# A change to a kernel

A Trainium2 kernel in Tile. Each change is traced through the code before it is run; then its result is given, and at the end why.

## The inputs

From the reference program:

~~~python
D_MODEL = 2048
BATCH = 1
SEQ = 256
DEPTH = 1
GRID_W = 64
CTX_LEN = 256
N_MOD = 9
D_FF = 5504
A_HEADS = 8
A_HEAD_DIM = 128
A_DIM = A_HEADS * A_HEAD_DIM
A_CHUNK = 128
ROWS_PER_CHUNK = A_CHUNK // GRID_W
SSD_HEADS = 16
SSD_HEAD_DIM = 64
SSD_DIM = SSD_HEADS * SSD_HEAD_DIM
SSD_GROUPS = 2
SSD_HPG = SSD_HEADS // SSD_GROUPS
SSD_STATE = 128
SSD_CHUNK = 128
CONV_W = 5
XBC_DIM = SSD_DIM + 2 * SSD_GROUPS * SSD_STATE
MIX_DIM = A_DIM + SSD_DIM
IN_COLS = 2 * A_DIM + SSD_DIM + XBC_DIM + 2 * SSD_HEADS
EPS = 1e-6
kernel_name = 'hybrid_gmlp_ssd_macaron_prefix_block'
_first_inputs = setup_inputs
_narrow_inputs = setup_inputs
~~~

The reference program's inputs, by name, type and shape:

~~~text
x: float32 [1, 256, 2048]
c: float32 [1, 2048]
ctx: float32 [1, 256, 2048]
c_ctx: float32 [2048]
w_mod: float32 [1, 2048, 18432]
b_mod: float32 [1, 18432]
norm_ffn1: float32 [1, 2048]
ffn1_w_gate: float32 [1, 2048, 5504]
ffn1_w_up: float32 [1, 2048, 5504]
ffn1_w_down: float32 [1, 5504, 2048]
norm_mix: float32 [1, 2048]
w_in: float32 [1, 2048, 4640]
conv_w: float32 [1, 5, 1536]
conv_b: float32 [1, 1536]
dt_bias: float32 [1, 2, 16]
a_log: float32 [1, 2, 16]
d_skip: float32 [1, 16]
ssd_norm_g: float32 [1, 1024]
gmlp_norm_g: float32 [1, 1024]
gmlp_norm_b: float32 [1, 1024]
gmlp_w_s: float32 [1, 8, 128, 128]
gmlp_b_s: float32 [1, 8, 128]
w_out: float32 [1, 2048, 2048]
norm_ffn2: float32 [1, 2048]
ffn2_w_gate: float32 [1, 2048, 5504]
ffn2_w_up: float32 [1, 2048, 5504]
ffn2_w_down: float32 [1, 5504, 2048]
norm_final: float32 [2048]
~~~

## The kernel

This version passes the check below. Parts that the changes do not touch are left out, as marked.

~~~python
from collections import deque
from contextlib import ExitStack
import concourse.bass as bass
import concourse.tile as tile
from concourse import mybir
from concourse.masks import make_identity
from concourse._compat import with_exitstack
F32 = mybir.dt.float32
F32R = mybir.dt.float32r
AF = mybir.ActivationFunctionType
ALU = mybir.AluOpType
PSUM = bass.MemoryType.PSUM
P = 128
D = 2048
KT = D // P
KP = KT // 2
DFF = 5504
FT = DFF // P
TX = 256
T = 512
A_DIM = 1024
SSD = 1024
NH = 16
EPS = 1e-6
O1 = 2048
O2 = 3072
O3 = 4608
NSLOT = 70
EARLY = 10
@with_exitstack
def tile_block(ctx: ExitStack, tc: tile.TileContext, a, out: bass.AP):
    nc = tc.nc
    cp = ctx.enter_context(tc.tile_pool(name="cp", bufs=1))
    sp = ctx.enter_context(tc.tile_pool(name="sp", bufs=NSLOT))
    rp = ctx.enter_context(tc.tile_pool(name="rp", bufs=7))
    wp = ctx.enter_context(tc.tile_pool(name="wp", bufs=3))
    gp = ctx.enter_context(tc.tile_pool(name="gp", bufs=4, space=PSUM))
    dp = ctx.enter_context(tc.tile_pool(name="dp", bufs=2, space=PSUM))
    mp = ctx.enter_context(tc.tile_pool(name="mp", bufs=2, space=PSUM))
    count = [0]
    def uid(s):
        count[0] += 1
        return f"{s}_{count[0]}"
    def slot(shape, dt=F32, n="s"):
        return sp.tile(shape, dt, tag="slot", name=uid(n))
    def const(shape, n, dt=F32):
        return cp.tile(shape, dt, tag=n, name=n)
    def small(t, src):
        nc.gpsimd.dma_start(t, src)
    def raw(shape, src):
        t = rp.tile(shape, F32, tag="raw", name=uid("raw"))
        nc.sync.dma_start(t, src)
        return t
    def split(src, shape):
        hi = wp.tile(shape, F32R, tag="hi", name=uid("hi"))
        lo = wp.tile(shape, F32R, tag="lo", name=uid("lo"))
        a = nc.scalar.copy(hi, src)
        b = nc.vector.tensor_tensor(lo, src, hi.bitcast(F32), op=ALU.subtract)
        if pinned[0]:
            pinned[0] -= 1
            tc.keep_in_program_order(a)
            tc.keep_in_program_order(b)
        return hi, lo
    pinned = [0]
    def loaded(shape, src):
        return lambda: split(raw(shape, src), shape)
    def loaded1(w, k0, nk, c0, n):
        def f():
            return parts_of(raw([P, nk, n], krows(w, k0, nk, c0, n)), nk, n)
        return f
    def parts_of(wr, nk, n):
        res = []
        for i in range(nk):
            h, l = slot([P, n], F32R, n="wh"), slot([P, n], F32R, n="wl")
            nc.scalar.copy(h, wr[:, i, :])
            nc.vector.tensor_tensor(l, wr[:, i, :], h.bitcast(F32), op=ALU.subtract)
            res.append((h, l))
        return res
    def bank():
        return gp.tile([P, 512], F32, tag="gu", name=uid("gu"))
    def dbank():
        return dp.tile([P, 512], F32, tag="dn", name=uid("dn"))
    def mbank():
        return mp.tile([P, 512], F32, tag="mi", name=uid("mi"))
    def mm3(ps, w, x, first, last):
        wh, wl = w
        xh, xl = x
        nc.tensor.matmul(ps, lhsT=wh, rhs=xh, start=first, stop=False)
        nc.tensor.matmul(ps, lhsT=wh, rhs=xl, start=False, stop=False)
        nc.tensor.matmul(ps, lhsT=wl, rhs=xh, start=False, stop=last)
    def krows(w, k0, nk, c0, n):
        return w[k0 * P:(k0 + nk) * P, c0:c0 + n].rearrange("(k p) n -> p k n", p=P)
    tt = nc.vector.tensor_tensor
    stt = nc.vector.scalar_tensor_tensor
    ts = nc.vector.tensor_scalar
    act = nc.scalar.activation
    ptt = nc.gpsimd.tensor_tensor
    bias_bc = const([P, 32], "bias_bc")
    small(bias_bc, a["dt_bias"].rearrange("o d h -> o (d h)").partition_broadcast(P))
    alog_bc = const([P, 32], "alog_bc")
    small(alog_bc, a["a_log"].rearrange("o d h -> o (d h)").partition_broadcast(P))
    dsk = const([P, NH], "dsk")
    small(dsk, a["d_skip"].partition_broadcast(P))
    cv = const([P, 2, KT], "cv")
    nc.sync.dma_start(cv[:, 0, :], a["c"].rearrange("b (p j) -> (b p) j", j=KT))
    nc.sync.dma_start(cv[:, 1, :], a["c_ctx"].rearrange("(p j) -> p j", j=KT))
    v1 = slot([P, P], n="v1")
    v2 = slot([P, P], n="v2")
    v3 = slot([P, P], n="v3")
    off = {}
    n1 = 0
    vectors = []
    for n, k in (("norm_ffn1", 16), ("norm_mix", 16), ("norm_ffn2", 16), ("conv_b", 12)):
        vectors.append((v1[n1:n1 + k, :], a[n].rearrange("o (r q) -> (o r) q", q=P)))
        off[n] = n1
        n1 += k
    vectors.append((v1[n1:n1 + 8, :], a["gmlp_b_s"].rearrange("o h q -> (o h) q")))
    off["gmlp_b_s"] = n1
    n1 += 8
    vectors.append((v2[0:60, :], a["conv_w"].rearrange("o w (r q) -> (o w r) q", q=P)))
    bm = a["b_mod"].rearrange("o (r q) -> (o r) q", q=P)
    vectors.append((v2[60:76, :], bm[128:144, :]))
    vectors.append((v3, bm[0:128, :]))
    xin = {}
    for q in range(4):
        for i in range(4):
            t = slot([P, 512], n="xin")
            src = (a["x"] if i < 2 else a["ctx"])[0]
            nc.sync.dma_start(t, src[(i % 2) * P:(i % 2 + 1) * P, q * 512:(q + 1) * 512])
            xin[i, q] = t
            if q and vectors and i % 2:
                nc.sync.dma_start(*vectors.pop(0))
    for dst, src in vectors:
        nc.sync.dma_start(dst, src)
    ident = const([P, P], "ident")
    make_identity(nc, ident)
    ones = const([P, P], "ones")
    nc.gpsimd.memset(ones, 1.0)
    sc = const([P, KT, 32], "sc")
    nc.gpsimd.memset(sc, 0.0)
    act(sc[:, :, 0:2].rearrange("p j v -> p v j"), cv, AF.Silu)
    def mask(n, step, mult, op):
        m = const([P, P], n)
        nc.gpsimd.affine_select(
            out=m, in_=ones, compare_op=op, fill=0.0, base=0,
            pattern=[[step, P]], channel_multiplier=mult,
        )
        return m
    LE = mask("LE", 1, -1, ALU.is_ge)
    LT = mask("LT", 1, -1, ALU.is_gt)
    GE = mask("GE", -1, 1, ALU.is_ge)
    GT = mask("GT", -1, 1, ALU.is_gt)
    tasks = []
    side = deque()
    credit = [0.0]
    def add(load, mm, steps=0, budget=0.0):
        tasks.append([load, mm, [], steps, budget])
    def then(f):
        tasks[-1][2].append(f)
    def work(budget):
        credit[0] = min(credit[0], 3.0) + budget
        while side and credit[0] > 0:
            cost, f = side.popleft()
            credit[0] -= cost
            f()
    def staged(items, lag=1):
        for t in range(len(items) + lag * (max(len(i) for i in items) - 1)):
            for j in range(len(items)):
                if j <= t and (t - j) % lag == 0 and (t - j) // lag < len(items[j]):
                    side.append(items[j][(t - j) // lag])
    def run():
        ready = deque()
        n = 0
        for t in range(len(tasks)):
            while n < len(tasks) and n <= t + 2:
                ready.append(tasks[n][0] and tasks[n][0]())
                n += 1
            load, mm, after, steps, budget = tasks[t]
            mm(ready.popleft())
            for f in after:
                f()
            step(steps)
            work(budget)
    XT = [slot([P, 2, TX], n="xt") for _ in range(KP)]
    XC = [slot([P, 2, TX], n="xc") for _ in range(KP)]
    def xpair(kp, v):
        return (XT if v == 0 else XC)[kp]
    def xcol(k, v):
        return xpair(k // 2, v)[:, k % 2, :]
    def rstd(r, src, n):
        ts(r, src, 1.0 / n, EPS, op0=ALU.mult, op1=ALU.add)
        act(r, r, AF.Sqrt)
        nc.vector.reciprocal(r, r)
    root_of_one = const([P, 1], "root_of_one")
    def root_table():
        tc.keep_in_program_order(act(root_of_one, ones[:, 0:1], AF.Sqrt))
    def rstd_rows(sums, nt):
        st = {}
        def total():
            ps = mbank()
            for j, pieces in enumerate(sums()):
                for i, x in enumerate(pieces):
                    nc.tensor.matmul(ps[:, j:j + 1], lhsT=x, rhs=ones[:, 0:1], start=(i == 0), stop=(i == len(pieces) - 1))
            st["ps"] = ps
        def root():
            r = slot([P, nt], n="r")
            rstd(r, st["ps"][:, 0:nt], D)
            dg = st["dg"] = slot([P, nt, P], n="dg")
            tt(dg, ident.unsqueeze(1).broadcast_to([P, nt, P]), r.unsqueeze(2).broadcast_to([P, nt, P]), op=ALU.mult)
        def spread():
            ps = mbank()
            nc.tensor.matmul(ps[:, 0:nt * P], lhsT=ones, rhs=st["dg"], start=True, stop=True)
            R = st["R"] = slot([P, nt * P], n="R")
            nc.scalar.copy(R, ps[:, 0:nt * P])
        return st, [(0.0, total), (1.0, root), (0.0, spread)]
    acc = []
    for kp in range(KP):
        for v in range(2):
            ps = bank()
            for k in range(2):
                for i in range(2):
                    kx = 2 * kp + k
                    nc.tensor.transpose(ps[:, k * TX + i * P:k * TX + (i + 1) * P],
                                        xin[2 * v + i, kx // 4][:, (kx % 4) * P:(kx % 4 + 1) * P], ident)
            x = xpair(kp, v)
            (nc.vector.tensor_copy if kp % 2 == 0 or v == 0 else nc.scalar.copy)(x, ps.rearrange("p (k t) -> p k t", k=2))
            sq = slot([P, 2, TX], n="sq")
            act(sq, x, AF.Square)
            if kp == 0:
                acc.append(sq)
            else:
                (ptt if v else tt)(acc[v], acc[v], sq, op=ALU.add)
    hh, hl = [], []
    def h_new():
        hh.clear()
        hl.clear()
        for _ in range(KT):
            hh.append(slot([P, T], F32R, n="hh"))
            hl.append(slot([P, T], F32R, n="hl"))
    def modulated(kp, vs, R, G, S, mul):
        st = {}
        a0, a1 = vs[0] * TX, (vs[-1] + 1) * TX
        def scale():
            for v in vs:
                st[v] = slot([P, 2, TX], n="xr")
                mul(st[v], xpair(kp, v), R(v).unsqueeze(1).broadcast_to([P, 2, TX]), op=ALU.mult)
        def affine():
            for i in range(2):
                k = 2 * kp + i
                t = st["t", i] = slot([P, a1 - a0], n="t")
                for v in vs:
                    act(t[:, v * TX - a0:(v + 1) * TX - a0], st[v][:, i, :], AF.Identity, scale=G(k, v), bias=S(k, v))
        def parts():
            for i in range(2):
                k = 2 * kp + i
                t, h = st["t", i], hh[k][:, a0:a1]
                nc.vector.tensor_copy(h, t)
                tt(hl[k][:, a0:a1], t, h.bitcast(F32), op=ALU.subtract)
        return [(0.0, scale), (0.1, affine), (1.06 * len(vs), parts)]
    vt = const([P, 272], "vt")
    def small_turn():
        vps = mbank()
        nc.tensor.transpose(vps[:, 0:n1], v1[0:n1, :], ident[0:n1, 0:n1])
        nc.tensor.transpose(vps[:, 128:204], v2[0:76, :], ident[0:76, 0:76])
        nc.tensor.transpose(vps[:, 256:384], v3, ident)
        nc.vector.tensor_copy(vt[:, 0:n1], vps[:, 0:n1])
        nc.vector.tensor_copy(vt[:, n1:n1 + 76], vps[:, 128:204])
        nc.vector.tensor_copy(vt[:, n1 + 76:], vps[:, 256:384])
    def vec(n, j, k=1):
        return vt[:, off[n] + j:off[n] + j + k]
    def convw(w, j):
        return vt[:, n1 + w * 12 + j:n1 + w * 12 + j + 1]
    def bmod(part, t, n):
        s = part * KT + t
        s = n1 + 76 + s if s < 128 else n1 + 60 + s - 128
        return vt[:, s:s + n]
    wmod = a["w_mod"][0].rearrange("(p j) n -> p j n", j=KT)
    MOD = [const([P, KT, 2 if p_ < 5 else 1], f"mod{p_}") for p_ in range(9)]
    def mod_load(part, tp, j0):
        n0 = part * D + tp * 256
        return wmod[:, j0:j0 + 4, n0:n0 + 256]
    def gemv(ps, w, j0, pin=None):
        for i in range(4):
            mm = nc.tensor.matmul(
                ps[32 * i:32 * i + 32, :], lhsT=sc[:, j0 + i, :], rhs=w(i),
                start=(j0 == 0), stop=(j0 == KT - 4),
            )
            if pin:
                pin(mm)
    def mod_take(ps, parts):
        st = {}
        def copy():
            st["m"] = slot([P, 512], n="m")
            nc.vector.tensor_copy(st["m"], ps)
        def turn():
            pt = mbank()
            for i in range(4):
                nc.tensor.transpose(pt[:, i * P:(i + 1) * P], st["m"][:, i * P:(i + 1) * P], ident)
            for i, (part, tp) in enumerate(parts):
                dst = MOD[part][:, 2 * tp:2 * tp + 2, :]
                nc.vector.tensor_reduce(
                    out=dst,
                    in_=pt[:, i * 256:(i + 1) * 256].rearrange("p (t g w) -> p t w g", g=4, w=32)[:, :, 0:2, :],
                    axis=mybir.AxisListType.X, op=ALU.add,
                )
                tt(dst, dst, bmod(part, 2 * tp, 2).unsqueeze(2).broadcast_to([P, 2, 2]), op=ALU.add)
        return copy, turn
    def scale_of(part, n, k0=0, k1=KT):
        m = MOD[part][:, k0:k1, :]
        stt(m, m, 1.0, vec(n, k0, k1 - k0).unsqueeze(2).broadcast_to([P, k1 - k0, m.shape[2]]),
            op0=ALU.add, op1=ALU.mult)
    def column(part):
        return lambda k, v: MOD[part][:, k, v:v + 1]
    def background():
        late = deque()
        for tp in range(0, KP, 2):
            ps = mbank()
            parts = ((2, tp), (2, tp + 1))
            for i in range(2):
                for j0 in range(0, KT, 4):
                    w = raw([P, 4, 256], mod_load(2, tp + i, j0))
                    gemv(ps[:, i * 256:(i + 1) * 256], lambda x: w[:, x, :], j0)
                    if late:
                        late.popleft()()
                    yield
            copy, turn = mod_take(ps, parts)
            copy()
            late.append(turn)
        late.popleft()()
        ts(MOD[2], MOD[2], 0.5, None, op0=ALU.mult)
        def close(accs, dst, bias):
            st = {}
            def total():
                ps = mbank()
                for g in range(4):
                    nc.tensor.matmul(ps[32 * g:32 * g + 32, :], lhsT=ones[:, 0:32], rhs=accs[g], start=True, stop=True)
                st["m"] = slot([P, 512], n="m")
                nc.scalar.copy(st["m"], ps)
            def turn():
                pt = mbank()
                for i in range(4):
                    nc.tensor.transpose(pt[:, i * P:(i + 1) * P], st["m"][:, i * P:(i + 1) * P], ident)
                tt(dst, pt.rearrange("p (t g w) -> p g t w", g=4, w=32)[:, :, :, 0], bias, op=ALU.add)
            return total, turn
        for p_ in (3, 4, 6, 7, 5, 8):
            nv = 2 if p_ < 5 else 1
            for q0 in range(0, 4, 4 // nv):
                accs = []
                for q in range(q0, q0 + 4 // nv):
                    acc = [slot([P, 512], n="macc") for _ in range(nv)]
                    accs += acc
                    n0 = p_ * D + q * 512
                    for j0 in range(0, KT, 2):
                        w = raw([P, 2, 512], wmod[:, j0:j0 + 2, n0:n0 + 512])
                        for i in range(2):
                            for v in range(nv):
                                s = sc[:, j0 + i, v:v + 1]
                                if j0 + i == 0:
                                    ts(acc[v], w[:, 0, :], s, None, op0=ALU.mult)
                                else:
                                    stt(acc[v], w[:, i, :], s, acc[v], op0=ALU.mult, op1=ALU.add)
                        if late:
                            late.popleft()()
                        yield
                if nv == 1:
                    dst = MOD[p_][:, :, 0].rearrange("p (g t) -> p g t", g=4)
                    bias = bmod(p_, 0, KT).rearrange("p (g t) -> p g t", g=4)
                else:
                    dst = MOD[p_][:, 4 * q0:4 * q0 + 8, :].rearrange("p (c t) v -> p c v t", c=2)
                    bias = bmod(p_, 4 * q0, 8).rearrange("p (c t) -> p c t", c=2).unsqueeze(2).broadcast_to([P, 2, 2, 4])
                    dst, bias = dst, bias
                late.extend(close(accs, dst, bias))
        while late:
            late.popleft()()
        ts(MOD[8], MOD[8], 0.5, None, op0=ALU.mult)
        scale_of(4, "norm_mix")
        scale_of(7, "norm_ffn2")
    bg = background()
    def step(n=1):
        for _ in range(n):
            next(bg, None)
    wg, wu, wd = (a["ffn1_w_" + n][0] for n in ("gate", "up", "down"))
    h_new()
    N0 = 3
    def first_mods(kp):
        ps = mbank()
        def piece(i, part, j0):
            w = raw([P, 4, 256], mod_load(part, kp, j0))
            return lambda: gemv(ps[:, i * 256:(i + 1) * 256], lambda x: w[:, x, :], j0, tc.keep_in_program_order)
        pieces = [piece(i, part, j0) for i, part in enumerate((1, 0)) for j0 in range(0, KT, 4)]
        return pieces, mod_take(ps, ((1, kp), (0, kp)))
    def first_mods_now(kp):
        pieces, take = first_mods(kp)
        for f in pieces:
            f()
        return take
    take = first_mods_now(0)
    R0, pieces = rstd_rows(lambda: [[acc[j // 2][:, i, (j % 2) * P:(j % 2 + 1) * P] for i in range(2)] for j in range(4)], 4)
    def first_h(kp, take, copied=False):
        scale, affine, parts = modulated(
            kp, (0, 1), lambda v: R0["R"][:, v * TX:(v + 1) * TX], column(1), column(0), ptt)
        if not copied:
            take[0]()
        scale[1]()
        take[1]()
        scale_of(1, "norm_ffn1", 2 * kp, 2 * kp + 2)
        affine[1]()
        parts[1]()
    pieces[0][1]()
    small_turn()
    for cost, f in pieces[1:]:
        f()
    first_h(0, take)
    first_h(1, first_mods_now(1))
    g0 = []
    def first_cols(kp, n, w):
        def mm(hl_):
            hi, lo = hl_
            if not g0:
                g0.extend([bank() for _ in range(4)] + [dbank() for _ in range(2)])
            for i in range(2):
                k = 2 * kp + i
                for t in range(N0):
                    c = slice(t * P, (t + 1) * P)
                    mm3(g0[n * N0 + t], (hi[:, i, c], lo[:, i, c]), (hh[k], hl[k]), k == 0, k == KT - 1)
                    for f in between.get((kp, n, i * N0 + t), ()):
                        f()
        def before(hl_):
            if n == 0 and kp + 2 < KP:
                weave(kp)
            mm(hl_)
        add(loaded([P, 2, N0 * P], krows(w, 2 * kp, 2, 0, N0 * P)), before)
    between = {}
    def weave(kp):
        pieces, take = first_mods(kp + 2)
        for j, f in enumerate(pieces):
            at = [0, 1, 3, 4, 6, 7, 9, 10][j]
            between.setdefault((kp, at // 6, at % 6), []).append(f)
        between.setdefault((kp, 1, 5), []).append(take[0])
        between.setdefault((kp + 1, 0, 1), []).append(lambda: first_h(kp + 2, take, True))
    def gated(dst, g, u):
        s = slot([P, T], n="sg")
        act(s, g, AF.Silu)
        tt(s, s, u, op=ALU.mult)
        h = slot([P, T], F32R, n="ah")
        l = slot([P, T], F32R, n="al")
        nc.scalar.copy(h, s)
        tt(l, s, h.bitcast(F32), op=ALU.subtract)
        dst.append((h, l))
    for kp in range(KP):
        for n, w in enumerate((wg, wu)):
            first_cols(kp, n, w)
    def pair(m, dst, steps):
        ps = {}
        def unit(n, w, k0):
            def mm(hl_):
                hi, lo = hl_
                if k0 == 0:
                    ps[n] = [bank(), bank()]
                for i in range(4):
                    k = k0 + i
                    for t in range(2):
                        c = slice(t * P, (t + 1) * P)
                        mm3(ps[n][t], (hi[:, i, c], lo[:, i, c]), (hh[k], hl[k]), k == 0, k == KT - 1)
            add(loaded([P, 4, 256], krows(w, k0, 4, m * P, 256)), mm, steps)
        for n, w in enumerate((wg, wu)):
            for k0 in range(0, KT, 4):
                unit(n, w, k0)
        for t in range(2):
            then(lambda t=t: gated(dst, ps[0][t], ps[1][t]))
    def down(m0, n, act_t, vs, after=lambda dg: None, steps=1, budget=0.0):
        a0, a1 = vs[0] * TX, (vs[-1] + 1) * TX
        def fold(d, ps):
            for v in vs:
                x = xcol(d, v)
                stt(x, ps[:, v * TX:(v + 1) * TX], MOD[2][:, d, v:v + 1], x, op0=ALU.mult, op1=ALU.add)
        def unit(dg, st, f0, fn):
            def mm(hl_):
                hi, lo = hl_
                if f0 == 0:
                    st.extend([(dbank if dg % 2 else bank)() for _ in range(2)])
                for dd in range(2):
                    c = slice(dd * P, (dd + 1) * P)
                    for i in range(fn):
                        f = f0 + i
                        h, l = act_t[f]
                        mm3(st[dd][:, a0:a1], (hi[:, i, c], lo[:, i, c]), (h[:, a0:a1], l[:, a0:a1]), f == 0, f == n - 1)
            add(loaded([P, fn, 256], krows(wd, m0 + f0, fn, dg * 256, 256)), mm, steps, budget)
        for dg in range(KP):
            st = []
            for f0 in range(0, n, 4):
                unit(dg, st, f0, min(4, n - f0))
            for dd in range(2):
                then(lambda dg=dg, dd=dd, st=st: fold(2 * dg + dd, st[dd]))
            then(lambda dg=dg: after(dg))
    def mixer_norm(v):
        st = {}
        def squares(kp):
            sq = slot([P, 2, TX], n="sq")
            act(sq, xpair(kp, v), AF.Square)
            if kp == 0:
                st["acc"] = sq
            else:
                tt(st["acc"], st["acc"], sq, op=ALU.add)
        def chain():
            R, pieces = rstd_rows(lambda: [[st["acc"][:, i, j * P:(j + 1) * P] for i in range(2)] for j in range(2)], 2)
            side.extend(pieces)
            staged([modulated(kp, (v,), lambda _: R["R"], column(4), column(3), ptt) for kp in range(KP)])
        return squares, chain
    m = 0
    chunks = [7, 8, 8, 6, 6, 8]
    for ci, n in enumerate(chunks):
        m0 = m
        act_t = []
        if m == 0:
            for t in range(N0):
                then(lambda t=t, dst=act_t: gated(dst, g0[t], g0[N0 + t]))
            m = N0
        while m < m0 + n:
            pair(m, act_t, 2 if ci == 0 else 1)
            m += 2
        if ci < len(chunks) - 1:
            down(m0, n, act_t, (0, 1))
    then(lambda: [None for _ in bg])
    then(root_table)
    for v in range(2):
        squares, chain = mixer_norm(v)
        down(m0, n, act_t, (v,), squares, 0, 0.7)
        if v == 0:
            then(h_new)
        then(lambda: work(1000))
        then(chain)
    win = a["w_in"][0]
    def tok_block(w, r0, c0, n, lh, ll, ks, pss, new, budget=2.0, lag=0):
        late = deque()
        nk = len(ks)
        def mms(idx, hi, lo, c):
            cs = slice(c * P, (c + 1) * P)
            k = ks[idx]
            mm3(pss[c][:, 0:n], (lh(k)[:, cs], ll(k)[:, cs]), (hi, lo), idx == 0, idx == nk - 1)
        def flush(cnt):
            while late and cnt:
                mms(*late.popleft())
                cnt -= 1
        def unit(u, un):
            def mm(hl_):
                if u == 0:
                    pss.extend([new() for _ in range(2)])
                if not lag:
                    hi, lo = hl_
                    hl_ = [(hi[:, i, :], lo[:, i, :]) for i in range(un)]
                for i in range(un):
                    mms(u + i, *hl_[i], 0)
                    late.append((u + i, *hl_[i], 1))
                    if len(late) > lag:
                        flush(1)
            add(loaded1(w, r0 + ks[u], un, c0, n) if lag else loaded([P, un, n], krows(w, r0 + ks[u], un, c0, n)),
                mm, 0, budget)
        for u in range(0, nk, 2):
            unit(u, min(2, nk - u))
        return flush
    KS = list(range(KT))
    hk = (lambda k: hh[k]), (lambda k: hl[k])
    def proj(c0, func, n, dst):
        pss = []
        tok_block(win, 0, c0, 512, hk[0], hk[1], KS, pss, bank)
        def take(c):
            t = slot([P, 512], n=n)
            act(t, pss[c], func)
            dst.append(t)
        for c in range(2):
            then(lambda c=c: take(c))
    zs = {0: [], 1: []}
    proj(O1, AF.Silu, "zs", zs[0])
    then(lambda: work(1000))
    pbc = []
    def bc_unit(k):
        def mm(hl_):
            hi, lo = hl_
            if k == 0:
                pbc.extend([bank()[:, 0:w] for w in (T, T, TX, TX)] + [dbank()[0:32, :]])
            for t, (ps, w) in enumerate(zip(pbc, (T, T, TX, TX, T))):
                c = slice(t * P, t * P + ps.shape[0])
                mm3(ps, (hi[:, c], lo[:, c]), (hh[k][:, 0:w], hl[k][:, 0:w]), k == 0, k == KT - 1)
        add(loaded([P, 544], win[k * P:(k + 1) * P, O2 + 8 * P:O3 + 32]), mm, 0, 1.9)
    for k in range(KT):
        bc_unit(k)
    sgb = []
    DT = const([P, 4, 32], "DT")
    AA = const([P, 4, 32], "AA")
    EX = const([P, 4, 96], "EX")
    DTE = const([P, 4, 32], "DTE")
    def dt_chain():
        st = {}
        def take():
            st["dts"] = slot([32, T], n="dts")
            nc.vector.tensor_copy(st["dts"], pbc[4])
            act(alog_bc, alog_bc, AF.Exp)
        def turn():
            pt = mbank()
            for i in range(4):
                nc.tensor.transpose(pt[:, i * 32:(i + 1) * 32], st["dts"][:, i * P:(i + 1) * P], ident[0:32, 0:32])
            xb = st["xb"] = slot([P, 4, 32], n="xb")
            tt(xb, pt[:, 0:P].rearrange("p (i h) -> p i h", h=32), bias_bc.unsqueeze(1).broadcast_to([P, 4, 32]), op=ALU.add)
            ee = st["ee"] = slot([P, 4, 32], n="ee")
            act(ee, xb, AF.Abs)
            act(ee, ee, AF.Exp, scale=-1.0)
        def plus():
            xb, ee = st["xb"], st["ee"]
            uu = slot([P, 4, 32], n="uu")
            ts(uu, ee, 1.0, None, op0=ALU.add)
            act(DT, uu, AF.Ln)
            cr = slot([P, 4, 32], n="cr")
            ts(cr, uu, -1.0, None, op0=ALU.add)
            tt(cr, ee, cr, op=ALU.subtract)
            nc.vector.reciprocal(uu, uu)
            tt(cr, cr, uu, op=ALU.mult)
            ts(xb, xb, 0.0, None, op0=ALU.max)
            tt(cr, cr, xb, op=ALU.add)
            tt(DT, DT, cr, op=ALU.add)
            stt(AA, DT, -1.0, alog_bc.unsqueeze(1).broadcast_to([P, 4, 32]), op0=ALU.mult, op1=ALU.mult)
        def sums():
            pe = mbank().rearrange("p (i c) -> p i c", i=4)
            af, ab = AA[:, :, 0:16], AA[:, :, 16:32]
            for o, w, m_, r_ in ((0, 16, GT, af), (16, 16, LT, ab), (64, 16, LE, af), (80, 16, GE, ab), (32, 32, ones, AA)):
                nc.tensor.matmul(pe[:, :, o:o + w], lhsT=m_, rhs=r_, start=True, stop=True)
            act(EX, pe[:, :, 0:96], AF.Exp)
            tt(DTE, DT, EX[:, :, 0:32], op=ALU.mult)
        return [(0.6, take), (0.4, turn), (2.4, plus), (0.2, sums)]
    def hb(v, n=8, w=64):
        return v.unsqueeze(2).broadcast_to([P, n, w])
    def dec(s, c, d, g):
        o = 32 + d * 16 + g * 8
        return hb(EX[:, s * 2 + c, o:o + 8])
# ... lines 635 to 640 left out
    BT = slot([P, 2, TX], n="BT")
    CT = slot([P, 2, TX], n="CT")
    def conv(j, pss, n):
        ns = 1 if j >= 10 else 2
        x, y = slot([P, ns, TX], n="cx"), slot([P, ns, TX], n="cy")
        def take():
            nc.scalar.copy(x, pss[n].rearrange("p (s t) -> p s t", s=ns))
            act(y, x, AF.Identity, scale=convw(2, j), bias=vec("conv_b", j))
        def taps():
            for q in (0, 1, 3, 4):
                o = q - 2
                d0, d1 = max(0, -o), TX - max(0, o)
                stt(y[:, :, d0:d1], x[:, :, d0 + o:d1 + o], convw(q, j), y[:, :, d0:d1], op0=ALU.mult, op1=ALU.add)
            if j >= 10:
                act(CT[:, j - 10, :], y[:, 0, :], AF.Silu)
                return
            if j >= 8:
                act(BT[:, j - 8, :], y[:, 0, :], AF.Silu)
            act(y, y, AF.Silu)
        def turn():
            pt = mbank()
            for i in range(4):
                nc.tensor.transpose(pt[:, i * P:(i + 1) * P], y[:, i // 2, (i % 2) * P:(i % 2 + 1) * P], ident)
            for i in range(4):
                s, c = i // 2, i % 2
                if j >= 8:
                    dst = btm[s][:, c, (j - 8) * P:(j - 7) * P]
                else:
                    dst = xtm[s, c, j // 4][:, (j % 4) * P:(j % 4 + 1) * P]
                (nc.vector.tensor_copy if i % 2 else nc.scalar.copy)(dst, pt[:, i * P:(i + 1) * P])
        return [(0.0, take), (2.4 if ns == 2 else 1.3, taps)] + ([(0.5, turn)] if j < 10 else [])
    def bc_side():
        c = [conv(8 + i, pbc, i) for i in range(4)]
        d = dt_chain()
        staged([c[2], c[3], c[0], c[1], d])
    then(bc_side)
    def x_block(j0, budget):
        pss = []
        def unit(k0):
            def mm(hl_):
                hi, lo = hl_
                if k0 == 0:
                    pss.extend([bank() for _ in range(4)])
                for i in range(2):
                    k = k0 + i
                    for t in range(4):
                        c = slice(t * P, (t + 1) * P)
                        mm3(pss[t], (hi[:, i, c], lo[:, i, c]), (hh[k], hl[k]), k == 0, k == KT - 1)
            add(loaded([P, 2, 512], krows(win, k0, 2, O2 + j0 * P, 512)), mm, 0, budget)
# ... lines 690 to 692 left out
    def h3(t):
        return t.rearrange("p (h e) -> p h e", h=8)
    prev = {}
    def states(d, g):
        c1, c2 = (0, 1) if d == 0 else (1, 0)
        xw, ps = {}, {}
        def weigh(s, c):
            def f():
                xw[s, c] = slot([P, 512], n="xw")
                ptt(h3(xw[s, c]), h3(xtm[s, c, g]),
                    hb(DTE[:, s * 2 + c, d * 16 + g * 8:d * 16 + g * 8 + 8]), op=ALU.mult)
            return f
        def mm(s, c):
            ps[s, c] = dbank()
            nc.tensor.matmul(ps[s, c], lhsT=btm[s][:, c, g * P:(g + 1) * P], rhs=xw[s, c], start=True, stop=True)
        def s1():
            mm(1, c1)
            h = prev[c1, d, g] = slot([P, 512], n="h")
            tt(h3(h), h3(ps[1, c1]), dec(1, c2, d, g), op=ALU.mult)
        def s2():
            mm(1, c2)
            h = prev[c1, d, g]
            tt(h, h, ps[1, c2], op=ALU.add)
        def s3():
            mm(0, c1)
            q = prev[c2, d, g] = slot([P, 512], n="q")
            tt(h3(q), h3(prev[c1, d, g]), dec(0, c1, d, g), op=ALU.mult)
            tt(q, q, ps[0, c1], op=ALU.add)
        return [[(0.2, weigh(1, c1)), (0.7, s1)], [(0.2, weigh(1, c2)), (0.7, s2)], [(0.2, weigh(0, c1)), (1.3, s3)]]
    cbt = {}
    def cbs():
        cb = mbank().rearrange("p (i q) -> p i q", i=4)
        for c in range(2):
            for g in range(2):
                cs = slice(c * P, (c + 1) * P)
                nc.tensor.matmul(cb[:, c * 2 + g, :], lhsT=BT[:, g, cs], rhs=CT[:, g, cs], start=True, stop=True)
        for n, m_ in (("U", LE), ("L", GE)):
            cbt[n] = slot([P, 4, P], n="cb")
            tt(cbt[n], cb, m_.unsqueeze(1).broadcast_to([P, 4, P]), op=ALU.mult)
    ys = {}
    mix = {}
    def heads(c, g):
        st = {}
        def ramps(hq):
            def f():
                h0 = g * 8 + hq * 4
                rf, rb = slot([P, 4, P], n="rf"), slot([P, 4, P], n="rb")
                tt(rf, LE.unsqueeze(1).broadcast_to([P, 4, P]), hb(AA[:, c, h0:h0 + 4], 4, P), op=ALU.mult)
                ptt(rb, GE.unsqueeze(1).broadcast_to([P, 4, P]), hb(AA[:, c, 16 + h0:20 + h0], 4, P), op=ALU.mult)
                st["r", hq] = rf, rb
            return f
        def decays(hq):
            def f():
                h0 = g * 8 + hq * 4
                rf, rb = st["r", hq]
                sg = mbank()
                nc.tensor.matmul(sg, lhsT=GT, rhs=rf, start=True, stop=False)
                nc.tensor.matmul(sg, lhsT=LT, rhs=rb, start=False, stop=True)
                es, w3 = slot([P, 4, P], n="es"), slot([P, 4, P], n="w3")
                act(es, sg.rearrange("p (h q) -> p h q", h=4), AF.Exp)
                for h in range(4):
                    ts(w3[:, h, :], cbt["U"][:, c * 2 + g, :], DT[:, c, h0 + h:h0 + h + 1], None, op0=ALU.mult)
                    stt(w3[:, h, :], cbt["L"][:, c * 2 + g, :], DT[:, c, 16 + h0 + h:17 + h0 + h], w3[:, h, :],
                        op0=ALU.mult, op1=ALU.add)
                st["w", hq] = es, w3
            return f
        def diag(hq):
            def f():
                es, w3 = st["w", hq]
                tt(w3, w3, es, op=ALU.mult)
                if hq == 0:
                    st["y"] = dbank()
                for h in range(4):
                    e = (hq * 4 + h) * 64
                    nc.tensor.matmul(st["y"][:, e:e + 64], lhsT=w3[:, h, :], rhs=xtm[0, c, g][:, e:e + 64],
                                     start=True, stop=True)
            return f
        def skip():
            y = ys[c, g] = slot([P, 512], n="y")
            ptt(h3(y), h3(xtm[0, c, g]), hb(dsk[:, g * 8:g * 8 + 8]), op=ALU.mult)
        def add():
            tt(ys[c, g], ys[c, g], st["y"], op=ALU.add)
        def off(d):
            def f():
                y = ys[c, g]
                cs = slice(c * P, (c + 1) * P)
                po = mbank()
                nc.tensor.matmul(po, lhsT=CT[:, g, cs], rhs=prev[c, d, g], start=True, stop=True)
                t2 = slot([P, 512], n="t2")
                o = 64 + d * 16 + g * 8
                tt(h3(t2), h3(po), hb(EX[:, c, o:o + 8]), op=ALU.mult)
                ptt(y, y, t2, op=ALU.add)
            return f
        def norm():
            y = ys[c, g]
            ptt(y, y, zs[g][c], op=ALU.mult)
            jk = slot([P, 512], n="jk")
            st["ss"] = slot([P, 1], n="ss")
            act(jk, y, AF.Square, accum_out=st["ss"])
        def norm2():
            rstd(st["ss"], st["ss"], 512)
            stt(ys[c, g], ys[c, g], st["ss"], sgb[g], op0=ALU.mult, op1=ALU.mult)
# ... lines 795 to 797 left out
    def to_feat(key, srcs):
        items = []
        for i in range(0, 4, 2):
            def f(i=i):
                pt = mbank()
                for k in range(2):
                    for c in range(2):
                        nc.tensor.transpose(pt[:, k * TX + c * P:k * TX + (c + 1) * P],
                                            srcs()[c][:, (i + k) * P:(i + k + 1) * P], ident)
                p3 = pt.rearrange("p (k t) -> p k t", k=2)
                h = slot([P, 2, TX], F32R, n="mixh")
                l = slot([P, 2, TX], F32R, n="mixl")
                nc.scalar.copy(h, p3)
                tt(l, p3, h.bitcast(F32), op=ALU.subtract)
                mix[key * 2 + i // 2] = h, l
            items.append((0.7, f))
        return items
    def group_gain(g):
        sgb.append(slot([P, 512], n="sgbc"))
        small(sgb[g], a["ssd_norm_g"][:, g * 512:(g + 1) * 512].partition_broadcast(P))
    def ssd(g):
        side.append((0.0, lambda: group_gain(g)))
        staged([i for d in range(2) for i in states(d, g)])
        n0, n1_ = heads(0, g), heads(1, g)
        staged(n0[0] + n1_[0])
        staged([n0[1], n1_[1]])
    def ssd_out(g):
        side.extend(to_feat(2 + g, lambda: [ys[0, g], ys[1, g]]))
# ... lines 826 to 828 left out
    def gate_weights(q):
        st = {}
        def load():
            st["w"] = slot([P, 4, P], n="wsr")
            small(st["w"], a["gmlp_w_s"][0, q * 4:q * 4 + 4].rearrange("h q k -> q h k"))
        def turn():
            pt = mbank()
            for i in range(4):
                nc.tensor.transpose(pt[:, i * P:(i + 1) * P], st["w"][:, i, :], ident)
            wsT.append(slot([P, 4, P], n="wsT"))
            nc.scalar.copy(wsT[q], pt.rearrange("p (i q) -> p i q", i=4))
        return [(1.0, load), (0.0, turn)]
    def v_norm(c):
        mv, rs = slot([P, 2], n="mv"), slot([P, 1], n="rs")
        def stats():
            st = slot([P, 2, 6], n="st")
            for q in range(2):
                nc.vector.bn_stats(st[:, q, :], v_[q][c])
            nc.vector.bn_aggr(mv, st.rearrange("p a b -> p (a b)"))
            rstd(rs, mv[:, 1:2], 1)
        def centre():
            for q in range(2):
                ts(v_[q][c], v_[q][c], mv[:, 0:1], rs, op0=ALU.subtract, op1=ALU.mult)
        return [(1.5, stats), (0.7, centre)]
    def v_affine(q):
        ws = {}
        def load():
            for n in ("gmlp_norm_g", "gmlp_norm_b"):
                ws[n] = slot([P, 512], n="gbc")
                small(ws[n], a[n][:, q * 512:(q + 1) * 512].partition_broadcast(P))
        def f():
            for n, op in (("gmlp_norm_g", ALU.mult), ("gmlp_norm_b", ALU.add)):
                for c in range(2):
                    ptt(v_[q][c], v_[q][c], ws[n], op=op)
        return [(0.5, load), (0.3, f)]
    def gate_heads(q, c):
        st = {}
        def mm():
            st["ps"] = mbank()
            for i in range(4):
                nc.tensor.matmul(st["ps"][:, i * P:(i + 1) * P], lhsT=wsT[q][:, i, :],
                                 rhs=v_[q][c][:, i * P:(i + 1) * P], start=True, stop=True)
        def gate():
            for i in range(4):
                x = u_[q][c][:, i * P:(i + 1) * P]
                stt(x, st["ps"][:, i * P:(i + 1) * P], vec("gmlp_b_s", q * 4 + i), x, op0=ALU.add, op1=ALU.mult)
        return [(0.0, mm), (1.0, gate)]
    def gmlp_side():
        staged([v_norm(c) for c in range(2)])
        staged([gate_weights(q) for q in range(2)])
        staged([v_affine(q) for q in range(2)])
    def u_side(q):
        staged([gate_heads(q, c) for c in range(2)])
        side.extend(to_feat(q, lambda: u_[q]))
# ... lines 883 to 896 left out
    Y = {}
    def residual(q, i):
        def f():
            pt = mbank()
            for k in range(4):
                nc.tensor.transpose(pt[:, k * P:(k + 1) * P], xcol(q * 4 + k, 0)[:, i * P:(i + 1) * P], ident)
            Y[i, q] = slot([P, 512], n="Y")
            nc.scalar.copy(Y[i, q], pt)
        return f
    grows = {}
    def gate_row(part, q):
        dg = slot([P, 4, P], n="dg")
        ptt(dg, ident.unsqueeze(1).broadcast_to([P, 4, P]),
            MOD[part][:, 4 * q:4 * q + 4, :].broadcast_to([P, 4, P]), op=ALU.mult)
        ps = mbank()
        nc.tensor.matmul(ps, lhsT=ones, rhs=dg, start=True, stop=True)
        grows[part, q] = slot([P, 512], n="grow")
        nc.scalar.copy(grows[part, q], ps)
    def rows(part, q):
        side.append((0.1, lambda: gate_row(part, q)))
    def residuals():
        for q in range(4):
            rows(5, q)
            side.extend([(0.1, residual(q, i)) for i in range(2)])
# ... lines 921 to 925 left out
    def row_rstd(i):
        sr = slot([P, 1], n="sr")
        nc.vector.tensor_reduce(out=sr, in_=ssq[i], axis=mybir.AxisListType.X, op=ALU.add)
        rstd(sr, sr, D)
        return sr
    h2 = [[], []]
    def ffn2_norm(i):
        st = {}
        cs = slice(i * P, (i + 1) * P)
        def start():
            if not h2[0]:
                for x, n in zip(h2, ("hh", "hl")):
                    x.extend(slot([P, 2, TX], F32R, n=n) for _ in range(KP))
            sr = row_rstd(i)
            for q in range(4):
                st[q] = slot([P, 512], n="xr")
                ts(st[q], Y[i, q], sr, None, op0=ALU.mult)
        def turn(q):
            pt = mbank()
            for k in range(4):
                nc.tensor.transpose(pt[:, k * P:(k + 1) * P], st[q][:, k * P:(k + 1) * P], ident)
            t = st["t", q] = slot([P, 4, P], n="t")
            for k in range(4):
                kx = q * 4 + k
                act(t[:, k, :], pt[:, k * P:(k + 1) * P], AF.Identity, scale=MOD[7][:, kx, :], bias=MOD[6][:, kx, :])
        def parts(q):
            t = st["t", q]
            for k in range(0, 4, 2):
                kk = q * 2 + k // 2
                h = h2[0][kk][:, :, cs]
                nc.vector.tensor_copy(h, t[:, k:k + 2, :])
                tt(h2[1][kk][:, :, cs], t[:, k:k + 2, :], h.bitcast(F32), op=ALU.subtract)
        return start, turn, parts
    def mixed_out(pss, q, i):
        t = slot([P, 512], n="t5")
        tt(t, pss[i], grows[5, q], op=ALU.mult)
        tt(Y[i, q], Y[i, q], t, op=ALU.add)
        jk = slot([P, 512], n="jk")
        act(jk, Y[i, q], AF.Square, accum_out=ssq[i][:, q:q + 1])
    N2 = [ffn2_norm(i) for i in range(2)]
    for q in range(4):
        pss = []
        flush = tok_block(a["w_out"][0], 0, q * 512, 512, *mixed, order, pss, bank, 4.0 if q < 2 else 1.3, 16 if q == 3 else 0)
        if q < 3:
            for i in range(2):
# ... lines 971 to 973 left out
    F = {}
# ... lines 975 to 977 left out
    def gain_rows():
        for q in range(4):
            rows(8, q)
            nf.append(slot([P, 512], n="nf"))
            small(nf[q], a["norm_final"][q * 512:(q + 1) * 512].unsqueeze(0).partition_broadcast(P))
    def silu(pg, srcs, n):
        for c in range(2):
            s = slot([P, 512], n="sg")
            act(s[:, 0:n], pg[c][:, 0:n], AF.Silu)
            srcs.append(s)
    def gate_up(pu, srcs, n):
        for c in range(2):
            s = srcs[c][:, 0:n]
            tt(s, s, pu[c][:, 0:n], op=ALU.mult)
    def transposed(srcs, n):
        for t0 in range(0, n // P, 2):
            tn = min(2, n // P - t0)
            pt = mbank()
            for k in range(tn):
                for c in range(2):
# ... lines 998 to 1005 left out
    def accumulate(pss, q, first):
        for i in range(2):
            if first:
                F[i, q] = slot([P, 512], n="F")
                nc.scalar.copy(F[i, q], pss[i])
            else:
                tt(F[i, q], F[i, q], pss[i], op=ALU.add)
    def down2(m0, n):
        for q in range(4):
            pss = []
            tok_block(wd, m0, q * 512, 512, lambda k: acts[m0 + k][0], lambda k: acts[m0 + k][1],
                      list(range(n)), pss, dbank if q % 2 else bank)
            then(lambda pss=pss, q=q: accumulate(pss, q, m0 == 0))
            if m0 == 32:
                then(lambda q=q: prepare(q))
    wr, wg0, pg0 = [], [], []
    def fetch(u):
        wr.append(raw([P, 2, 512], krows(wg, 2 * u, 2, 0, 512)))
    def cut(u):
        wg0.extend(parts_of(wr[u], 2, 512))
    def gate0(c, k0, k1):
        for k in range(k0, k1):
            if k == 0:
                pg0.append(bank())
            h, l = (x(k)[:, c * P:(c + 1) * P] for x in h2p)
            mm3(pg0[c], (h, l), wg0[k], k == 0, k == KT - 1)
    def start2(i):
        mixed_out(pss, 3, i)
        N2[i][0]()
    def turn2(i, q):
        N2[i][1](q)
    def parts2(i, q):
        N2[i][2](q)
# ... lines 1039 to 1049 left out
    for b, n in enumerate(blocks):
# ... lines 1051 to 1053 left out
        else:
            tok_block(wg, 0, b * 512, n, *h2p, KS, pg, bank)
            tasks[len(tasks) - 5][2].append(lambda srcs=srcs, n=blocks[b - 1]: transposed(srcs, n))
        srcs = []
# ... lines 1058 to 1060 left out
        if b % 2 == 0 and 0 < b < 10:
            down2(done, 8)
            done += 8
        tok_block(wu, 0, b * 512, n, *h2p, KS, pu, bank)
        then(lambda pu=pu, srcs=srcs, n=n: gate_up(pu, srcs, n))
    then(root_table)
# ... lines 1067 to 1071 left out
    def prepare(q):
        for i in range(2):
            ptt(F[i, q], F[i, q], grows[8, q], op=ALU.mult)
            ptt(Y[i, q], Y[i, q], F[i, q], op=ALU.add)
    def last_mm(q, i, k):
        cs = slice(i * P, (i + 1) * P)
        if k == 0:
            psl[q, i] = (dbank if q % 2 else bank)()
        h, l = acts[done + k]
        mm3(psl[q, i], (h[:, cs], l[:, cs]), ws[q, k], k == 0, k == 2)
    def last_out(q, i):
        y = Y[i, q]
        tt(F[i, q], psl[q, i], grows[8, q], op=ALU.mult)
        tt(y, y, F[i, q], op=ALU.add)
        jk = slot([P, 512], n="jk")
        act(jk, y, AF.Square, accum_out=ssq[i][:, q:q + 1])
        if q < 3:
            ptt(y, y, nf[q], op=ALU.mult)
    def finish(i):
        sr = row_rstd(i)
        for q in (0, 3, 1, 2):
            o = slot([P, 512], n="o")
            if q == 3:
                nc.vector.scalar_tensor_tensor(o, Y[i, q], sr, nf[q], op0=ALU.mult, op1=ALU.mult)
            elif q == 2:
                ts(o, Y[i, q], sr, None, op0=ALU.mult)
            else:
                act(o, Y[i, q], AF.Identity, scale=sr)
            nc.sync.dma_start(out[0, i * P:(i + 1) * P, q * 512:(q + 1) * 512], o)
    units = [(q, k0, nk, loaded1(wd, done + k0, nk, q * 512, 512)) for q in range(4) for k0, nk in ((0, 2), (2, 1))]
    def early(us):
        for q, k0, nk, load in us:
            for x, p in enumerate(load()):
                ws[q, k0 + x] = p
# ... lines 1106 to 1109 left out
            def mm(_, q=q, k0=k0, nk=nk):
                for x in range(nk):
                    last_mm(q, 0, k0 + x)
# ... lines 1113 to 1115 left out
        add(None, lambda _, q=q: [last_mm(q, 1, k) for k in range(3)])
# ... lines 1117 to 1121 left out
_INS = [
# ... lines 1123 to 1127 left out
def kernel(**inputs):
# ... lines 1129 to 1135 left out
    for name in _INS:
        v = _np.ascontiguousarray(inputs[name])
        arrays[f"in_{name}_dram"] = v
        args[name] = nc.dram_tensor(f"in_{name}_dram", v.shape, _mybir.dt.from_np(v.dtype), kind="ExternalInput").ap()
    out = nc.dram_tensor("out_0_dram", (1, TX, D), F32, kind="ExternalOutput").ap()
# ... lines 1141 to 1145 left out
~~~

## The check

Each version is built for the chip and then run in the instruction-level simulator with its race detector on. The run must end, and the outputs must be finite and agree with the reference within bounds. A version can fail by a data race, a semaphore race, a deadlock, NaN or inf, wrong values, a read of memory that it has not written, or a refusal by the build. The simulator fills memory that was never written with NaN and refuses most reads of bytes that still belong to an earlier tile. Tile gives a tile its slot at its first write; tiles of one tag take their slots in the order in which the code first writes them, while other ready work may be reordered; a deadlock over slots is found when the kernel is built.

## Change 1, to the kernel above

~~~diff
--- before.py
+++ after.py
@@ -389,12 +389,7 @@
             return lambda: gemv(ps[:, i * 256:(i + 1) * 256], lambda x: w[:, x, :], j0, tc.keep_in_program_order)
         pieces = [piece(i, part, j0) for i, part in enumerate((1, 0)) for j0 in range(0, KT, 4)]
         return pieces, mod_take(ps, ((1, kp), (0, kp)))
-    def first_mods_now(kp):
-        pieces, take = first_mods(kp)
-        for f in pieces:
-            f()
-        return take
-    take = first_mods_now(0)
+    mods = [first_mods(kp) for kp in range(2)]
     R0, pieces = rstd_rows(lambda: [[acc[j // 2][:, i, (j % 2) * P:(j % 2 + 1) * P] for i in range(2)] for j in range(4)], 4)
     def first_h(kp, take, copied=False):
         scale, affine, parts = modulated(
@@ -406,12 +401,9 @@
         scale_of(1, "norm_ffn1", 2 * kp, 2 * kp + 2)
         affine[1]()
         parts[1]()
-    pieces[0][1]()
-    small_turn()
-    for cost, f in pieces[1:]:
+    (total, root, spread), (m0, take0), (m1, take1) = [f for _, f in pieces], *mods
+    for f in (*m0[:5], total, *m0[5:], small_turn, root, *m1[:1], spread, *m1[1:2], lambda: first_h(0, take0), *m1[2:], take1[0]):
         f()
-    first_h(0, take)
-    first_h(1, first_mods_now(1))
     g0 = []
     def first_cols(kp, n, w):
         def mm(hl_):
@@ -430,7 +422,7 @@
                 weave(kp)
             mm(hl_)
         add(loaded([P, 2, N0 * P], krows(w, 2 * kp, 2, 0, N0 * P)), before)
-    between = {}
+    between = {(0, 0, 1): [lambda: first_h(1, take1, True)]}
     def weave(kp):
         pieces, take = first_mods(kp + 2)
         for j, f in enumerate(pieces):
~~~

### Trace

1. The diff, hunk by hunk.
   - Hunk 1 removes `first_mods_now` and adds `mods = [first_mods(kp) for kp in range(2)]`. It touches tag "raw" (7 slots), two `mbank()` tiles (tag "mi", 2 slots), and the gemv closures.
   - Hunk 2 replaces the sequence total, small_turn, root, spread, first_h(0), mods 1, first_h(1) with one flat interleaving. It touches tags "mi" and "slot", `vt`, `MOD[0]` and `MOD[1]`.
   - Hunk 3 seeds `between` with `first_h(1, take1, True)` at key (0, 0, 1).

2. Names. `pieces` holds three (cost, function) pairs, so `(total, root, spread)` receives three functions. `*mods` supplies two pairs, which unpack into `(m0, take0), (m1, take1)`. Each of m0 and m1 has 2 x 4 = 8 closures. The slices m0[:5] and m0[5:] cover 0..4 and 5..7. The slices m1[:1], m1[1:2] and m1[2:] cover 0, 1 and 2..7. The later `m0 = m` rebinds a name after the loop has consumed it. Every closure still runs once.

3. Raw slots. Do 16 loads ahead of any gemv exceed 7 slots?
   - `raw` emits `nc.sync.dma_start(t, src)` at once, so loads 0..15 stand in the code before gemv 0.
   - Load 7 needs the slot of load 0, which m0[0] releases. Load 8 needs m0[1], and load 15 needs m1[0], whose operand is load 8.
   - No gemv needs a load later than its own, and the `bias_bc`, `cv` and vector loads precede all of these.
   - The old code already placed 8 loads ahead with 7 slots. The dependency chain here runs forward only, so this tag closes by itself.

4. Accumulation bits. Does `total` between m0[4] and m0[5] disturb ps0?
   - `total` writes its own `mbank()`, a different bank, and the Trainium skill's PSUM page limits a first_mm clear to the bank and quadrants written.
   - Within ps0, m0[4] is part 0 with j0 = 0, so it restarts over columns 256:512. Columns 0:256 finished with m0[3], and their data stays.
   - The gemvs for the four values of i write separate 32-partition quadrants. The sums are intact.

5. The "mi" tag has 2 slots, and a slot is given at the first write, so the early `mbank()` calls in `first_mods` hold nothing yet. The first writes in code order are:
   - ps0 at m0[0];
   - the total bank, tps, at `total`;
   - vps at `small_turn`;
   - ps1 at m1[0];
   - the spread bank, sps, at `spread`;
   - pt of take0's turn, inside `first_h(0, take0)`.

6. Walking those slots, with A and B as the two.
   - ps0 takes A. Its only reader is `nc.vector.tensor_copy(st["m"], ps)` in take0[0], which stands inside `first_h(0, take0)`.
   - tps takes B. Its reader is `ts(r, src, ...)` in `root`.
   - vps comes before `root` in the code and needs a free slot. The `ts` of `root` depends only on `total`, and it writes "slot" tile r. The vt copies of `small_turn` write the constant `vt`, not tag "slot", so no earlier unwritten "slot" tile blocks r. The scheduler may take `ts` early, B is released, and vps takes B. This point closes.
   - The three copies into `vt` release vps.
   - ps1 takes B at m1[0]. Its only reader is take1[0], the last entry of the loop.
   - sps now needs a slot. A holds ps0 until take0[0] and B holds ps1 until take1[0].

7. Can take0[0] run before `spread`, since ps0 is complete once m0[7] has run?
   - Its data is ready, and ready work on another engine may be reordered.
   - However, it writes `st["m"] = slot([P, 512], n="m")`, a tile of tag "slot" for which this copy is the first write. Tiles of one tag are first written in code order.
   - The "slot" first writes in code order here are r and dg in `root`, then R in `spread` (`nc.scalar.copy(R, ps[:, 0:nt * P])`), then m in take0[0].
   - The copy into m therefore cannot be placed before the copy into R.
   - The number of free slots among the 70 does not matter, because the order of first writes is what binds.

8. The cycle follows.
   - The copy into R reads sps, so it follows the spread matmul `nc.tensor.matmul(ps[:, 0:nt * P], lhsT=ones, rhs=st["dg"], ...)`.
   - That matmul is the first write of sps and needs A or B.
   - A is released only by the copy into m, and that copy must follow the first write of R.
   - B is released only by take1[0], which writes another "slot" tile m still later. It also needs m1[1..7].
   - Neither exit is open.

9. Could ps0 be read out first, or ps1 be placed later, in another schedule?
   - ps1 is first written by m1[0], which precedes `spread` in the loop tuple. The order of first writes in tag "mi" therefore puts ps1 before sps. `tc.keep_in_program_order` on those matmuls gives no freedom the other way.
   - If take0[0] could come before m1[0], A would be free, but it still comes behind R by the "slot" order.
   - tps and vps are already counted as released, so the count cannot improve.

10. The old order, for contrast. `first_mods_now(0)` left ps0 in A, and then total, vps and sps passed in turn through B. ps1 was first written only after `first_h(0, take)`. At sps only ps0 was held, so R was written, and then m. The single m1[0] ahead of `spread` is what fills the second slot.

11. Hunk 3.
    - `weave(0)` uses `between.setdefault((0, 0, 1), [])`, which appends to the seeded list, so `first_h(1)` runs once at i * N0 + t = 1 and the piece of kp = 2 follows.
    - `hh[2]`, `hl[2]`, `hh[3]` and `hl[3]` are written there, and they are first read by the tasks with kp = 1.
    - take1[0] would have filled its m before `take[1]()` reads it, and `copied=True` skips a second copy.
    - At that point ps of kp = 2 holds one "mi" slot and pt uses the other. The hunk is sound by itself.

12. Operands and engines are the same as before, with no new instruction kind and no new shape. The omitted lines (parts of heads, to_feat, x_block, transposed, ffn2_norm and kernel) come later in the program and do not bear on this stretch.

13. Weighing. Raw loads, accumulation flags, names and the seeded `between` all close. The slot cycle in steps 6 to 9 depends on no timing. ps0 and ps1 occupy both "mi" slots when `spread` needs one, and the copy that would free ps0 is held behind R by the order of tag "slot". It is met before any value is computed, while slots are assigned at build time. The forecast is a deadlock over slots.

Verdict before the run: it deadlocks (chance of passing: 4 in 100).

### Result

The version deadlocked.

~~~text
DeadlockException: Deadlock detected!
Tile mi_122_439 (needed by I-440, InstMatmult from kernel.py::212) is waiting for a slot of tag 'mi' of pool 'mp' (bufs=2); all of that tag's slots are held by mi_100_347, mi_109_364.
Tile raw_143_517 (needed by I-518, InstDMACopy from kernel.py::52) is waiting for a slot of tag 'raw' of pool 'rp' (bufs=7); all of that tag's slots are held by raw_111_367, raw_112_369, raw_113_371, raw_114_373, raw_115_375, raw_116_377, raw_117_379.
If the tiles on a line above must be live at the same time, raise bufs= for their tag or give some of them another tag.
  line 1133, in kernel: with _tile.TileContext(nc) as tc:
~~~

## Trying a fix

Steps 6 to 8 found this fault. The waiting `mi_122_439` is their spread bank; holders `mi_100_347` and `mi_109_364` are ps0 and ps1. The raw line is a consequence: `raw_111_367` to `raw_117_379` are the operands of m1[1] to m1[7], stuck behind `spread`.

~~~diff
--- before.py
+++ after.py
@@ -403,5 +403,5 @@
         parts[1]()
     (total, root, spread), (m0, take0), (m1, take1) = [f for _, f in pieces], *mods
-    for f in (*m0[:5], total, *m0[5:], small_turn, root, *m1[:1], spread, *m1[1:2], lambda: first_h(0, take0), *m1[2:], take1[0]):
+    for f in (*m0[:5], total, *m0[5:], small_turn, root, take0[0], *m1[:1], spread, *m1[1:2], lambda: first_h(0, take0, True), *m1[2:], take1[0]):
         f()
     g0 = []
~~~

With `take0[0]` after `root`, its `m` is first written before R, so ps0 leaves its slot once m0[7] is done. ps1 and the spread bank then fit in the two "mi" slots, and the turn inside `first_h(0, take0, True)` follows the spread bank. The flag prevents a second copy. One "slot" tile lives slightly longer, which the 70 slots should bear. A later cycle around `first_h(1, take1, True)` is the remaining risk, though its bank count closes. Chance of passing: 90 in 100.

The patched version passed the check.

The run confirms that copying ps0 out before `spread` ends the deadlock; the patched version was not run on a chip. The patch cures the fault. It gives up little: the copy of ps0 now stands ahead of R in tag "slot", so its `m` is live through `spread`, while the interleaving of `m1` and the seeded `between` entry stay. Another place to mend is `rstd_rows`, whose two banks could come from `dbank`, as tag "dn" has no use yet at this first call. `mixer_norm` calls `rstd_rows` too, and there `down` also takes banks of tag "dn", so that call would have to be traced or given its own choice of bank.

## Why change 1 failed

The deciding rule, that tiles of one tag are first written in code order, is stated in the check. It orders the copy out of ps0 behind R once that copy stands after `spread` in the code, although its data is ready.

Before the change, ps1 was first written only after `first_h(0, take)`. At `spread` ps0 was then the one long-lived holder, and the other "mi" slot served the short-lived banks in turn.

On a chip. The build stops while the instructions are being ordered, so no program exists and nothing reaches a chip.

The trace in hindsight. Steps 6 to 8 decided it and hold. The message confirms the two holders and the waiting matmul. The failing build bears out step 9 for the order as written; the patched version moves `take0[0]` in the code, which that step did not weigh. Step 3's closure of tag `raw` as a cause of its own fits too: the patched version passes with the same loads and the same seven slots. Step 11's finding that the seeded `between` entry is sound agrees with the patched version, which keeps it, though no run tested that hunk alone. Step 12 is wrong in its list of left-out parts: `to_feat` and `ffn2_norm` are printed in full. This does not touch the cause, and no deciding step rested on left-out lines.

To carry over. When matmul groups are interleaved so that a second accumulator bank opens before the first is read out, list the holders of that PSUM tag at each new first write. Then check whether the copy that frees a bank must itself first-write a tile of another tag behind one fed by the waiting bank.
